# A change to a kernel

A Trainium2 kernel in raw Bass. Each change is traced through the code before it is run; then its result is given, and at the end why.

## The inputs

From the reference program:

~~~python
D_MODEL = 1024
BATCH = 1
SEQ = 256
DEPTH = 1
CTX_LEN = 256
GRID_W = 64
D_MIX = D_MODEL
HEAD_DIM = 64
D_POOL = D_MIX // 4
D_RWKV = (D_MIX - D_POOL) // 2
D_HGRN = D_MIX - D_POOL - D_RWKV
POOL_WINDOWS = (2, 4, 8, 16)
N_POOL_GROUPS = len(POOL_WINDOWS)
POOL_GROUP = D_POOL // N_POOL_GROUPS
H_RWKV = D_RWKV // HEAD_DIM
H_HGRN = D_HGRN // HEAD_DIM
LORA_W = 64
LORA_A = 64
N_DIR = 2
HGRN_CHUNK = 32
D_RWKV_IN = 3 * D_RWKV + N_DIR * (LORA_W + LORA_A)
D_IN = D_POOL + D_RWKV_IN + 2 * D_HGRN + N_DIR * D_HGRN + D_MIX
ALPHA = float((2 * DEPTH) ** 0.25)
BETA = float((8 * DEPTH) ** -0.25)
LN_EPS = 1e-5
GN_EPS = 64e-5
RMS_EPS = 1e-6
DEPTH_2 = 2
SB_HEADS = 8
FOX_HEADS = 8
DSA_HEADS = 8
DSA_KV_HEADS = 2
DSA_GROUP = DSA_HEADS // DSA_KV_HEADS
IDX_HEADS = 4
IDX_DIM = 64
BRANCH_WIDTH = SB_HEADS * HEAD_DIM
N_BRANCH = 3
D_FF = 4 * D_MODEL
ROPE_THETA = 500000.0
ROT_DIM = HEAD_DIM // 4
Q_BLOCK = 128
TOPK_MAX = 256
NORM_EPS = 1e-6
COL_TOTAL = sum(COL_SIZES)
def setup_inputs(seed=0):
    out = dict(first_inputs(seed))
    for name, value in second_inputs(seed + 1).items():
        if name != "x":
            out[name + "_2"] = value
    return out
def setup_inputs(seed=0):
    import zlib
    import numpy as np
    out = dict(_drawn_inputs(seed))
    spreads = {}
    factors = {'rwkv_a0': 4.52,
     'rwkv_gn_g': 3.821,
     'rwkv_gn_b': 5.895,
     'hgrn_norm_g': 3.7,
     'g_final_2': 7.443,
     'pool_scale': 3.165}
    for name, (base, spread) in spreads.items():
        noise = np.random.default_rng([zlib.crc32(name.encode()), seed]).standard_normal(out[name].shape)
        drawn = base * np.exp(spread * noise) if base else spread * noise
        out[name] = jnp.asarray(drawn.astype(out[name].dtype))
    for name, factor in factors.items():
        out[name] = (out[name] * factor).astype(out[name].dtype)
    return out
~~~

## The kernel

This version passes the check below. Parts that the changes do not touch are left out, as marked.

~~~python
from contextlib import ExitStack
import numpy as np
import concourse.bass as bass
from concourse import mybir
F32 = mybir.dt.float32
I32 = mybir.dt.int32
ALU = mybir.AluOpType
ACT = mybir.ActivationFunctionType
AX = mybir.AxisListType.X
P = 128
D = 1024
KT = D // P
T = 256
HALF = 64
MODC = 3 * D
N_RW = 384
JT = N_RW // P
D_IN = 4224
COLS2 = 7244
FF = 4 * D
LAYERS = 2
HEADS = 8
LN_EPS, GN_EPS, RMS_EPS, NORM_EPS = 1e-5, 64e-5, 1e-6, 1e-6
ALPHA = float(2 ** 0.25)
DECAY = float(np.exp(-0.5))
NEG = -1e38
TOPK = 64
TAKEN = -3e38
SLOTS = 3
NB = 8
CONST = {}
FIRST_CONST = 3 * P
def constants():
    parts, layer_parts = [], []
    def put(name, a, to=parts):
        CONST[name] = (sum(p.shape[1] for p in to), a.shape[1], to is layer_parts)
        to.append(np.asarray(a, np.float32))
# ... lines 38 to 43 left out
        up = (r // (2 * b) == c // (2 * b)) & (r // b % 2 == 0) & (c // b % 2 == 1)
# ... lines 45 to 49 left out
    for g, win in enumerate((2, 4, 8, 16)):
# ... lines 51 to 53 left out
        a = (row[:, None] == row[None, :]) & (x[:, None] >= lo[None, :]) & (x[:, None] <= hi[None, :])
        put(f"pool{g}", a / (hi - lo + 1)[None, :] - (r == c))
    s = np.concatenate([np.arange(P), np.arange(T)])[None, :]
    t = np.concatenate([np.arange(P)[:, None].repeat(P, 1), P + np.arange(P)[:, None].repeat(T, 1)], 1)
    put("strict", s < t, layer_parts)
    put("unstrict", s >= t, layer_parts)
    put("causal", np.where(s <= t, 0.0, NEG), layer_parts)
    put("keep", (np.arange(2 * T) % P != 0)[None, :].repeat(P, 0))
    k, m = r % HALF, c % HALF
    same = r // HALF == c // HALF
    put("rot", np.where(same & (m < 8) & (k == m + 8), -1.0, np.where(same & (m >= 8) & (m < 16) & (k == m - 8), 1.0, 0.0)),
        layer_parts)
    ch = np.arange(P) % HALF
    inv = np.float32(500000.0) ** (-(np.arange(0, 16, 2, dtype=np.float32)) / np.float32(16))
    put("freq", np.where(ch < 16, inv[ch % 8], 0.0)[:, None])
    return np.concatenate(parts, 1), np.concatenate(layer_parts, 1)
N_CONST, N_CONST2 = [x.shape[1] for x in constants()]
STACK_A = [("mod_b", 24), ("rwkv_w0", 6), ("rwkv_a0", 6), ("rwkv_k_k", 3), ("rwkv_k_a", 3), ("rwkv_r_k", 6),
           ("rwkv_gn_g", 3), ("rwkv_gn_b", 3), ("hgrn_lb_logits", 6), ("hgrn_norm_g", 3), ("pool_scale", 2),
           ("ln_g", 8), ("ln_b", 8), ("rwkv_shift", 33)]
STACK_B = [("g_mix_2", 16), ("g_mlp_2", 16), ("g_final_2", 8)]
ROWS_A = sum(n for _, n in STACK_A)
ROWS_B = sum(n for _, n in STACK_B)
COL = {}
for _n, (_name, _rows) in enumerate(STACK_A + STACK_B):
    COL[_name] = sum(n for _, n in (STACK_A + STACK_B)[:_n])
def rows_of(w, k0, k1, c0, c1):
    return w[k0 * P:k1 * P, c0:c1].rearrange("(k p) n -> p k n", p=P)
FIRST = ([("mod_w", 512 * n, 512 * n + 512) for n in range(6)]
# ... lines 83 to 85 left out
LAYER_IN = [[(0, 3080, 512)],
# ... lines 87 to 90 left out
N_IN = len(LAYER_IN)
LAYER_CHUNKS = N_IN + 3 + 2 + 8 + 8
assert LAYER_CHUNKS % SLOTS == 0
PIECES = [1] * len(FIRST) + [len(x) for x in LAYER_IN] + [1] * (LAYER_CHUNKS - N_IN)
def landed(n):
    return 16 * sum(PIECES[m] for m in range(n % SLOTS, n + 1, SLOTS))
SLOT_PER_LAYER = [16 * sum(PIECES[len(FIRST) + i] for i in range(LAYER_CHUNKS) if (len(FIRST) + i) % SLOTS == s)
                  for s in range(SLOTS)]
class Banks:
    def __init__(self, sem, name, plan, loops=0, first=0, banks=NB):
        self.plan, self.loops, self.first, self.banks = plan, loops, first, banks
        self.filled = sem(name + "_filled")
        self.emptied = {"A": sem(name + "_emptied_act"), "D": sem(name + "_emptied_dve")}
        self.at = {g: k for k, (g, _) in enumerate(plan) if g}
        self.n_filled = sum(1 for g, _ in plan if g)
        self.n_emptied = {e: sum(1 for g, x in plan if g and x == e) for e in "AD"}
        assert not loops or len(plan) % banks == 0
    def bank(self, g):
        return self.first + self.at[g] % self.banks
    def _full(self, g):
        return sum(1 for x, _ in self.plan[:self.at[g] + 1] if x)
    def _empty(self, g):
        e = self.plan[self.at[g]][1]
        return e, sum(1 for x, y in self.plan[:self.at[g] + 1] if x and y == e)
    def start(self, eng, which):
        if self.loops:
            sem, n = (self.filled, self.n_filled) if which == "P" else (self.emptied[which], self.n_emptied[which])
            eng.sem_inc(sem, n)
    def wait_filled(self, eng, g, it=0, before=0):
        n = self._full(g) + (0 if before or not self.loops else self.n_filled)
        eng.wait_ge(self.filled, it * self.n_filled + n)
    def wait_emptied(self, eng, g, it=0, before=0):
        e, n = self._empty(g)
        n += 0 if before or not self.loops else self.n_emptied[e]
        eng.wait_ge(self.emptied[e], it * self.n_emptied[e] + n)
    def wait_free(self, pe, g, it=0):
        k, before = self.at[g] - self.banks, 0
        while k < 0 or not self.plan[k][0]:
            if k < 0:
                if not self.loops or before:
                    return
                k, before = k + len(self.plan), 1
            else:
                k -= self.banks
        self.wait_emptied(pe, self.plan[k][0], it, before)
    def wait_all(self, eng):
        for e in "AD":
            if self.n_emptied[e]:
                eng.wait_ge(self.emptied[e], self.n_emptied[e] * (self.loops + 1 if self.loops else 1))
R_STEPS, H_STEPS = 13, 11
TURN = "RHHRHRHRHRHRHRHRHRHRHRRR"
def interleave(rwkv, hgrn):
    assert TURN.count("R") == R_STEPS and TURN.count("H") == H_STEPS
    for x in TURN:
        next(rwkv if x == "R" else hgrn)
    assert next(rwkv, None) is None and next(hgrn, None) is None
def padded(plan, banks=NB):
    return plan + [(None, None)] * (-len(plan) % banks)
PLAN_SETUP = ([("colsC", "D")] + [(f"mod{n}", "A") for n in range(4)] + [(f"xr{g}", "D") for g in range(4)]
              + [(f"mod{n}", "A") for n in range(4, 6)]
              + [("colsA", "D"), ("colsB", "D"), ("modT", "D")] + [(f"xt{k}", "A") for k in range(KT)]
              + [(f"fh{t}", "A") for t in range(12)] + [(f"u{t}", "D") for t in range(11)]
              + [("pv0", "D"), ("pv1", "D")] + [(f"g{n}", "A") for n in range(4)]
              + [(f"pool{n}", "A") for n in range(2)] + [(f"pmix{n}", "D") for n in range(2)])
H_BANKS, R_BANKS = 3, 5
PLAN_HGRN = padded([x for d in range(2) for x in
                    [(f"itok{d}", "A")] + [(f"diag{h}{d}", "D") for h in range(2)]
                    + [(f"lev{l}{h}{d}", "D") for l in range(7) for h in range(2)]
                    + [(f"cross{h}{d}", "A") for h in range(2)] + [ (f"ktok{d}", "A"), (f"state{d}", "D"), (f"o{d}", "D")]], H_BANKS)
PLAN_LORA = [(f"{x}{d}{j}", "A") for d in range(2) for j in range(JT) for x in ("w", "a")]
def plan_rwkv(d):
    p = [(f"kk{d}", "A"), (f"bonus{d}", "D"), (f"ktok{d}", "A"), (f"btok{d}", "A"), (f"vtok{d}", "A")]
    p += [(f"{x}{g}{d}", "D") for x in ("lbT", "lb", "lk", "ak", "ab") for g in range(2)]
    for l in range(1, 7):
        p += [(f"w{l}{g}{d}", "A") for g in range(2)]
        for g in range(2):
            p += [(f"x{l}{g}{d}", "D")] + ([(f"xt{l}{g}{d}", "D")] if l < 6 else [])
    for c in range(4):
        p += [(f"rhs{c}{d}", "A"), (f"u{c}{d}", "A")] + ([(f"y{c}{d}", "D")] if c >= 2 else [])
        p += [(f"s{c}{d}", "D")] if c < 3 else []
    return p
PLAN_RWKV = padded(plan_rwkv(0) + plan_rwkv(1), R_BANKS)
PLAN_READ = ([(f"ysum{n}", "D") for n in range(2)] + [(f"osq{n}", "A") for n in range(2)]
             + [(f"yvar{n}", "A") for n in range(2)] + [(f"wo{k}", "D") for k in range(KT)] + [("lnsum", "D"), ("lnvar", "A")])
DOTS = ((0, (0, 1, 2, 3)), (1, (0, 1)), (1, (2, 3)))
STEPS = [("B", h) for h in range(HEADS)] + [("A", h) for h in range(HEADS)] + [("C", h) for h in range(HEADS)]
def plan_layer():
# ... lines 178 to 191 left out
    p += [(f"br{b}{n}", "D") for b in range(3) for n in range(4)] + [(f"out{n}", "D") for n in range(4)] + [("ss2", "A")]
    p += [(f"up{n}", "A") for n in range(16)] + [(f"dn{n}", "D") for n in range(8)]
    return padded(p)
PLAN_LAYER = plan_layer()
PLAN_END = [("ssf", "A")] + [(f"fin{m}{n}", "A") for m in range(2) for n in range(2)]
def build(nc, a, out, first=True, second=True, dump=None):
    ctx = ExitStack()
    with ctx:
        sems = {}
        def sem(name):
            if name not in sems:
                sems[name] = ctx.enter_context(nc.semaphore(name))
            return sems[name]
        arena = ctx.enter_context(nc.sbuf_tensor("arena", [P, 207 * 256], F32))
        top = [0]
        def take(n, shape=None):
            v = arena[:, top[0]:top[0] + n]
            top[0] += n
            assert top[0] <= 207 * 256, top[0]
            if shape:
                names = "abcd"[:len(shape)]
                v = v.rearrange("p (" + " ".join(names) + ") -> p " + " ".join(names),
                                **{x: s for x, s in zip(names, shape)})
            return v
        psum = ctx.enter_context(nc.psum_tensor("psum", [P, NB, 512], F32))
# ... lines 217 to 224 left out
        EPS = [LN_EPS, GN_EPS, RMS_EPS, 1e-12]
        base = top[0]
        def eps(x):
            return epsc[:, EPS.index(x):EPS.index(x) + 1]
        def cst(name):
            o, n, of_layers = CONST[name]
            return (const2 if of_layers else const)[:, o:o + n]
        def cst_int(name):
            return cst(name).bitcast(I32)
        def col(name, n=0):
            return cols[:, COL[name] + n:COL[name] + n + 1]
# ... lines 236 to 258 left out
        sa = take(12 * 512, (2, 6, 512))
        lq, lk, li, pi, se = take(T), take(512), take(512), take(512), take(512)
        ql, kl = take(2 * T, (2, T)), take(2 * T, (2, T))
        acc = take(512, (4, P))
        cross = take(2 * P, (2, P))
        itok, ktok = take(512, (4, P)), take(2 * P, (2, P))
# ... lines 265 to 270 left out
        slot1 = ring[:, 1].rearrange("p k n -> p (k n)").rearrange("p (u t) -> p u t", t=P)
        nlb, akm, abm, rkt, rbt, rvt = [slot1[:, n:n + k] for n, k in ((0, 8), (8, 4), (12, 4), (16, 4), (20, 4), (24, 4))]
        rrhs, ru, rs, stmp = [slot1[:, n] for n in range(28, 32)]
        xi, xti, ww, lkm = [ring[:, 2, 2 * n:2 * n + 2, :].rearrange("p a b -> p (a b)").rearrange("p (u t) -> p u t", t=P)
                            for n in range(4)]
        e1, e2, mid = take(4), take(4), take(4)
        end_first = top[0]
        txw = rl
        sqr = rlkv[:, 0:JT * T]
        sqo, yc, rsd, rso = [v.rearrange("p a b -> p (a b)")[:, 0:JT * T] for v in (xi, xti, ww, lkm)]
        top[0] = share
        x4 = take(4 * D, (4, D))
# ... lines 283 to 286 left out
        assert top[0] > share + (JT * T + 9 * 512)
        xt = take(KT * 512, (KT, 512))
        pv = take(2 * T, (2, T))
        pooled = take(2 * T, (2, T))
# ... lines 291 to 319 left out
        fc, fe, fs, fn = [take(T) for _ in range(4)]
        fct = take(16, (2, 8))
        qcr, qir = yy[:, 0:4], yy[:, 4:6]
        top_attn = top[0]
        top[0] = work0
        sq = take(KT * T, (KT, T))
        assert top[0] <= top_attn
        hff = arena[:, base + KT * T:base + KT * T + 32 * T].rearrange("p (k t) -> p k t", t=T)
        assert KT * T + 32 * T <= (2 * KT + 36) * T
        fin = arena[:, base + KT * T:base + KT * T + 2 * D].rearrange("p (m n) -> p m n", m=2)
        setup = Banks(sem, "setup", PLAN_SETUP)
        hg = Banks(sem, "hgrn", PLAN_HGRN, JT, R_BANKS, H_BANKS)
        lora = Banks(sem, "lora", PLAN_LORA)
        rw = Banks(sem, "rwkv", PLAN_RWKV, JT, 0, R_BANKS)
        rd = Banks(sem, "read", PLAN_READ)
        ly = Banks(sem, "layer", PLAN_LAYER, LAYERS)
        en = Banks(sem, "end", PLAN_END)
        s_slot = [sem(f"slot{s}_landed") for s in range(SLOTS)]
        s_used = sem("chunks_used")
        s_const = sem("constants_landed")
        s_tables = sem("tables_landed")
        s_in = sem("inputs_landed")
        s_out = sem("out_landed")
        def bank(b, g):
            return psum[:, b.bank(g), :]
        def flip(ap, d):
            v = ap.rearrange("p (s t) -> p s t", t=T)
            return v[:, :, ::-1] if d else v
        def pair(ap, n):
            return seqs(ap[:, bass.ds(n, 1), :].rearrange("p a t -> p (a t)"))
        def flat2_(ap):
            return ap.rearrange("p (u t) -> p u t", t=P)
        def ht_flat(k):
            return ht[:, k, :]
        def seqs(ap):
            return ap.rearrange("p (s t) -> p s t", t=T)
        def use_chunk(pe, n, l=0):
            s = n % SLOTS
            pe.wait_ge(s_slot[s], l * SLOT_PER_LAYER[s] + landed(n))
            return ring[:, s]
        def vars_of():
            return dict(xr=xr, ht=ht)
        N_SMALL = len(STACK_A) + len(STACK_B) + 5
        block = ctx.enter_context(nc.Block())
        @block.sync
        def _(sp):
            sp.dma_start(const[:, 0:FIRST_CONST], a["const"][:, 0:FIRST_CONST]).then_inc(s_const, 16)
            for n, (w, c0, c1) in enumerate(FIRST):
                if not first:
                    sp.sem_inc(s_slot[n % SLOTS], 16)
                    if n == 1:
                        sp.dma_start(const[:, FIRST_CONST:], a["const"][:, FIRST_CONST:]).then_inc(s_tables, 16)
                    continue
                if n >= SLOTS:
                    sp.wait_ge(s_used, n - SLOTS + 1)
                if n == 16:
                    sp.wait_ge(sem("heads_done"), 1)
                sp.dma_start(ring[:, n % SLOTS, :, 0:c1 - c0], rows_of(a[w][0], 0, KT, c0, c1)).then_inc(
                    s_slot[n % SLOTS], 16)
                if n == 1:
                    sp.dma_start(const[:, FIRST_CONST:], a["const"][:, FIRST_CONST:]).then_inc(s_tables, 16)
            def chunk(l, i, pieces):
                n = len(FIRST) + i
                sp.wait_ge(s_used, l * LAYER_CHUNKS + n - SLOTS + 1)
                sp.sem_inc(sem("loads_begun"), 1)
                for dst, src in pieces:
                    sp.dma_start(dst, src).then_inc(s_slot[n % SLOTS], 16)
            def slot(i):
                return ring[:, (len(FIRST) + i) % SLOTS]
            def layer_row(w, l, rows, c0, c1, k0=0, k=KT):
                v = w.rearrange("l k n -> (l k) n")
                return v[bass.ds(l * rows + k0 * P, k * P), c0:c1].rearrange("(k p) n -> p k n", p=P)
# ... lines 392 to 447 left out
        def norm_sum(pe, take_bank, b, g, ready, l):
            v = take_bank(b, g, l)
            for k in range(KT):
                pe.wait_ge(sem(ready), l * KT + k + 1)
                mm = pe.matmul(v[:, 0:T], cst("ones"), sq[:, k, :], start=k == 0, stop=k == KT - 1)
            mm.then_inc(b.filled, 1)
        def rwkv_tensor(pe, j, d, take_bank, turn):
# ... lines 455 to 468 left out
            def scores(name, left, right, chunks=range(4)):
                for h in range(2):
                    b = take_bank(rw, f"{name}{h}{d}", j)
                    r = slice(h * HALF, (h + 1) * HALF)
                    for i, c in enumerate(chunks):
                        q = (i if right is rlr else c) * P
                        mm = pe.matmul(b[:, i * P:(i + 1) * P], left[r, c * P:(c + 1) * P], right[r, q:q + P], start=True, stop=True)
                    mm.then_inc(rw.filled, 1)
            scores("lbT", rla, pexc)
            scores("lb", pexc, rla)
            scores("lk", km, pexc)
            scores("ak", km, rlr, (2, 3))
            scores("ab", rla, rlr, (2, 3))
            yield
            def units(name, left, right, g):
                b = take_bank(rw, name, j)
                for u in range(4):
                    mm = pe.matmul(b[:, u * P:(u + 1) * P], left[:, 4 * g + u, :], right[:, 4 * g + u, :], start=True, stop=True)
                mm.then_inc(rw.filled, 1)
            for l in range(1, 7):
                for g in range(2):
                    rw.wait_emptied(pe, f"x{l - 1}{g}{d}" if l > 1 else f"lbT{g}{d}", j)
                    rw.wait_emptied(pe, f"xt{l - 1}{g}{d}" if l > 1 else f"lb{g}{d}", j)
                    units(f"w{l}{g}{d}", nlb, xi, g)
                for g in range(2):
                    rw.wait_emptied(pe, f"w{l}{g}{d}", j)
                    units(f"x{l}{g}{d}", xti, ww, g)
                    if l < 6:
                        units(f"xt{l}{g}{d}", ww, xti, g)
                yield
            rw.wait_emptied(pe, f"vtok{d}", j)
            rw.wait_emptied(pe, f"x61{d}", j)
            halves = [slice(h * HALF, (h + 1) * HALF) for h in range(2)]
            for c in range(4):
                b = take_bank(rw, f"rhs{c}{d}", j)
                for h, r in enumerate(halves):
                    pe.matmul(b[:, r], lkm[:, 4 * h + c, :], rvt[:, c, r], start=h == 0, stop=False, skip_group_check=True)
                if c:
                    rw.wait_emptied(pe, f"s{c - 1}{d}", j)
# ... lines 508 to 511 left out
                if c >= 2:
# ... lines 513 to 515 left out
                    for h, r in enumerate(halves):
                        pe.matmul(y[r, 0:P], rvt[:, c, r], akm[:, 2 * h + q, :], start=False, stop=False, skip_group_check=True)
                rw.wait_emptied(pe, f"rhs{c}{d}", j)
                for h, r in enumerate(halves):
                    mm = pe.matmul(u[:, r], xi[:, 4 * h + c, :], rrhs[:, r], start=True, stop=True)
                mm.then_inc(rw.filled, 1)
                if c < 3:
# ... lines 523 to 525 left out
                if c >= 2:
                    for h, r in enumerate(halves):
                        mm = pe.matmul(y[r, 0:P], ru[:, r], abm[:, 2 * h + q, :], start=False, stop=h == 1, skip_group_check=True)
                    mm.then_inc(rw.filled, 1)
                if c < 3:
                    pe.matmul(b[:, 0:P], rbt[:, c, :], ru, start=False, stop=True).then_inc(rw.filled, 1)
                yield
        def hgrn_tensor(pe, j, d, take_bank, turn):
# ... lines 534 to 538 left out
            def pair_scores(g, keys, queries):
                for h in range(2):
                    b = take_bank(hg, f"{g}{h}{d}", j)
                    r = slice(h * HALF, (h + 1) * HALF)
                    for m in range(2):
                        mm = pe.matmul(b[:, m * P:(m + 1) * P], keys[r, m * P:(m + 1) * P],
                                       queries[r, m * P:(m + 1) * P], start=True, stop=True)
                    mm.then_inc(hg.filled, 1)
            pe.wait_ge(sem("h_level_ready"), j * 18 + d * 9 + 1)
            pair_scores("diag", lk[:, T:2 * T], lq)
            yield
            for l in range(7):
                pe.wait_ge(sem("h_level_ready"), j * 18 + d * 9 + l + 1)
                pair_scores(f"lev{l}", kl[:, l % 2], ql[:, l % 2])
                yield
            pe.wait_ge(sem("h_level_ready"), j * 18 + d * 9 + 8)
            for h in range(2):
                b = take_bank(hg, f"cross{h}{d}", j)
                r = slice(h * HALF, (h + 1) * HALF)
                pe.matmul(b[:, 0:P], kl[r, 1, 0:P], ql[r, 1, P:2 * P], start=True, stop=True).then_inc(hg.filled, 1)
            yield
            pe.wait_ge(sem("h_level_ready"), j * 18 + d * 9 + 9)
            b = take_bank(hg, f"ktok{d}", j)
            for c in range(2):
                mm = turn(b[:, c * P:(c + 1) * P], kl[:, 0, c * P:(c + 1) * P])
            mm.then_inc(hg.filled, 1)
            hg.wait_emptied(pe, f"ktok{d}", j)
# ... lines 566 to 572 left out
            b = take_bank(hg, f"o{d}", j)
            pe.matmul(b[:, 0:T], hstate, ql[:, 0], start=True, stop=False, skip_group_check=True)
            for h in range(2):
                r = slice(h * HALF, (h + 1) * HALF)
                pe.matmul(b[r, 0:P], itok[:, 2, r], acc[:, 2 * h, :], start=False, stop=False, skip_group_check=True)
                pe.matmul(b[r, P:2 * P], itok[:, 2, r], cross[:, h, :], start=False, stop=False, skip_group_check=True)
                mm = pe.matmul(b[r, P:2 * P], itok[:, 3, r], acc[:, 2 * h + 1, :], start=False, stop=h == 1,
                               skip_group_check=True)
            mm.then_inc(hg.filled, 1)
# ... lines 582 to 586 left out
            def tiles(g, w, cs, src=ht, ks=KT, ready=None):
                b = take_bank(ly, g, l)
                for i, c in enumerate(cs):
                    for k in range(ks):
                        if ready and i == 0:
                            pe.wait_ge(sem(ready), l * KT + k + 1)
                        mm = pe.matmul(b[:, i * T:(i + 1) * T], w[:, k, c:c + P], src[:, k, :], start=k == 0, stop=k == ks - 1)
                mm.then_inc(ly.filled, 1)
            def tokens(g, w, c, n, m=None):
                b = take_bank(ly, g, l)
                for i, mm_ in enumerate((0, 1) if m is None else (m,)):
                    for k in range(KT):
                        mm = pe.matmul(b[:, i * n:(i + 1) * n], ht[:, k, mm_ * P:(mm_ + 1) * P], w[:, k, c:c + n],
                                       start=k == 0, stop=k == KT - 1)
                mm.then_inc(ly.filled, 1)
# ... lines 602 to 666 left out
                def gate_tile(k0, k1):
                    for k in range(k0, k1):
                        mm = pe.matmul(gate[:, 0:T], w[:, k, i % 4 * P:(i % 4 + 1) * P], ht[:, k, :], start=k == 0, stop=k == KT - 1)
                    return mm
# ... lines 671 to 725 left out
        def _(pe):
            ident, ones, blocks = cst("ident"), cst("ones"), cst("blocks")
            def used():
                pe.drain().then_inc(s_used, 1)
            def take_bank(b, g, it=0):
                b.wait_free(pe, g, it)
                return bank(b, g)
            def turn(dst, src):
                n = src.shape[0]
                return pe.transpose(dst, src, ident[0:n, 0:n])
            def parameter_columns():
                pe.wait_ge(s_in, 16 * N_SMALL)
                for g, st, n in (("colsA", stackA, ROWS_A), ("colsB", stackB, ROWS_B)):
                    turn(take_bank(setup, g)[:, 0:n], st[0:n, :]).then_inc(setup.filled, 1)
            def raw_latent():
                pe.wait_ge(sem("x_landed"), 32)
                for g in range(4):
                    b = take_bank(setup, f"xr{g}")
                    for k in range(2):
                        for m in range(2):
                            o = k * T + m * P
                            mm = turn(b[:, o:o + P], x4[:, 2 + m, (2 * g + k) * P:(2 * g + k + 1) * P])
                    mm.then_inc(setup.filled, 1)
# ... lines 749 to 751 left out
            if first:
# ... lines 753 to 775 left out
                def project(g, w, c0, n0=0, n1=512):
                    b = take_bank(setup, g)
                    for k in range(KT):
                        if g == "fh0":
                            setup.wait_emptied(pe, f"xt{k}")
                        mm = pe.matmul(b[:, n0:n1], w[:, k, c0:c0 + P], xt[:, k, n0:n1], start=k == 0, stop=k == KT - 1)
                    return mm
# ... lines 783 to 899 left out
        def norm_scalar(act, b, g, squares, l, done, emptied, wait):
            act.activation(rsq[:, 0:1], one_, ACT.Sqrt)
            for k in range(KT):
                wait(k)
                act.activation(sq[:, k, :], xr[:, k, :], ACT.Square)
                done(squares)
            b.wait_filled(act, g, l)
            emptied(b, act.activation(rsq, bank(b, g)[:, 0:T], ACT.Sqrt, bias=eps(NORM_EPS), scale=1.0 / D))
        def layer_scalar(act, l, copy, done, emptied):
            def out_of(g, dst, scale=1.0, n=2):
                ly.wait_filled(act, g, l)
                b = bank(ly, g)
                src = b[:, 0:n * T]
                emptied(ly, copy(dst, src.rearrange("p (a t) -> p a t", a=n) if n == 2 else src, scale))
            norm_scalar(act, ly, "ss1", "squares1", l, done, emptied, lambda k: ly.wait_emptied(act, f"dn{k}", l, before=1))
            out_of("qc0", qcr[:, 0:2])
            out_of("qc1", qcr[:, 2:4])
# ... lines 917 to 932 left out
            act.wait_ge(sem("queries_cleared"), 1)
            for x, dst, scale in (("qa", qa, 1.0), ("ka", ka, 1.0), ("va", va, 1.0), ("qb", qb, 0.125), ("kb", kb, 1.0), ("vb", vb, 1.0)):
                if x == "va":
                    for n, (m, hs) in enumerate(DOTS):
# ... lines 937 to 941 left out
                for n in range(2):
                    if x[0] == "v":
                        ly.wait_filled(act, f"{x}{n}", l)
                        emptied(ly, copy(dst[:, n, :], bank(ly, f"{x}{n}")))
                    elif x[0] == "q":
                        ly.wait_filled(act, f"{x}{n}", l)
                        for par in range(2):
                            r = slice(par * HALF, (par + 1) * HALF)
                            ins = copy(dst[r, 4 * n + par:4 * n + 4:2], bank(ly, f"{x}{n}")[r].rearrange("p (a t) -> p a t", a=2), scale)
                        emptied(ly, ins)
                    else:
                        out_of(f"{x}{n}", dst[:, 2 * n:2 * n + 2], scale)
            def weights_out(i):
                ly.wait_filled(act, f"wT{i}", l)
                emptied(ly, copy(wt[:, i % 2, :], bank(ly, f"wT{i}")[:, 0:384]))
            def values_out(i):
                kind, h = STEPS[i]
                ly.wait_filled(act, f"o{i}", l)
                r = slice(h % 2 * HALF, h % 2 * HALF + HALF)
                emptied(ly, copy(br[r, "ABC".index(kind), h // 2, :], bank(ly, f"o{i}")[r, 0:T]))
            for i in range(len(STEPS) + 1):
# ... lines 963 to 984 left out
                if i:
                    values_out(i - 1)
            norm_scalar(act, ly, "ss2", "squares2", l, done, emptied, lambda k: ly.wait_emptied(act, f"out{k // 2}", l))
            for n in range(16):
                ly.wait_filled(act, f"up{n}", l)
                emptied(ly, act.activation(hff[:, 2 * n:2 * n + 2, :], bank(ly, f"up{n}").rearrange("p (a t) -> p a t", a=2), ACT.Relu))
        def rwkv_scalar(act, j, d, copy, done, emptied):
            if d:
# ... lines 993 to 1016 left out
            done(f"r_decays{d}")
            for g, dst in (("ktok", rkt), ("btok", rbt), ("vtok", rvt)):
                rw.wait_filled(act, f"{g}{d}", j)
                emptied(rw, copy(dst.rearrange("p c t -> p (c t)"), bank(rw, f"{g}{d}")))
            yield
            yield
# ... lines 1023 to 1033 left out
        def hgrn_scalar(act, j, d, copy, done, emptied):
# ... lines 1035 to 1038 left out
            act.sem_inc(sem("turns_begun"), 1)
            act.activation(flip(lk, d), pair(hz, 3 * d + j), ACT.Sigmoid, scale=-1.0)
            act.activation(flip(pi, d), pair(hz, 3 * d + j), ACT.Sigmoid)
            copy(flip(li, d), pair(hi, j))
            copy(flip(lq, d), pair(hq, j))
            done(f"h_loaded{d}")
            hg.wait_filled(act, f"itok{d}", j)
# ... lines 1046 to 1058 left out
        def _(act):
            def copy(dst, src, scale=1.0):
                return act.activation(dst, src, ACT.Copy, scale=scale)
            def done(name):
                act.drain().then_inc(sem(name), 1)
            def emptied(b, ins):
                ins.then_inc(b.emptied["A"], 1)
            def angles():
                act.wait_ge(sem("angles_ready"), 1)
                act.activation(sin, ht_flat(0), ACT.Sin)
                act.activation(cos, ht_flat(1), ACT.Sin)
                done("rotary_ready")
# ... lines 1071 to 1075 left out
            if first:
# ... lines 1077 to 1087 left out
                for k in range(KT):
                    setup.wait_filled(act, f"xt{k}")
                    b = bank(setup, f"xt{k}")
                    for s in range(2):
                        ins = act.activation(xt[:, k, s * T:(s + 1) * T], b[:, s * T:(s + 1) * T], ACT.Identity,
                                             bias=modc[:, k, 1 - s:2 - s], scale=modc[:, KT + k, 1 - s:2 - s])
                    emptied(setup, ins)
# ... lines 1095 to 1135 left out
                done("y_squared")
                for x, dst, e, ready in (("osq", rso, RMS_EPS, "o_scales"), ("yvar", rsd, GN_EPS, "y_scales")):
                    for n, k in ((0, 2), (1, 1)):
                        rd.wait_filled(act, f"{x}{n}")
                        emptied(rd, act.activation(dst[:, 2 * n * T:(2 * n + k) * T], bank(rd, f"{x}{n}")[:, 0:k * T], ACT.Ln,
                                                   bias=eps(e), scale=1.0 / HALF))
                    act.drain()
                    act.activation(dst, dst, ACT.Exp, scale=-0.5)
                    done(ready)
                act.wait_ge(sem("ln_centred"), 1)
# ... lines 1146 to 1151 left out
            if second:
# ... lines 1153 to 1156 left out
                norm_scalar(act, en, "ssf", "squares_f", 0, done, emptied,
                            lambda k: ly.wait_emptied(act, f"dn{k}", LAYERS, before=1))
                for m in range(2):
                    for n in range(2):
                        en.wait_filled(act, f"fin{m}{n}")
                        emptied(en, copy(fin[:, m, n * 512:(n + 1) * 512], bank(en, f"fin{m}{n}")))
        def normed(dve, gain, fence, done, ready):
            dve.reciprocal(rsq, rsq)
            fence()
            for k in range(KT):
                dve.scalar_tensor_tensor(ht[:, k, :], xr[:, k, :], gain[:, k:k + 1], rsq, ALU.mult, ALU.mult)
                done(ready)
        def first_vector(dve, done, emptied, bc, fence, held):
# ... lines 1170 to 1186 left out
            dve.tensor_scalar(lbc[:, :, 0:1], lbw.unsqueeze(2), 0.0, None, ALU.max)
            fence()
            dve.tensor_scalar(lbc[:, :, 1:2], lbc[:, :, 0:1], -1.0, 1.0, ALU.mult, ALU.add)
            dve.wait_ge(sem("rotary_ready"), 1)
            for t in range(11):
                setup.wait_filled(dve, f"u{t}")
                b, u = seqs(bank(setup, f"u{t}")), seqs(us[:, t, :])
                if t < JT:
                    b, u = b[:, 1:2], u[:, 1:2]
                dve.tensor_scalar(u, b, col("rwkv_shift", 11 + t), None, ALU.mult)
                fence()
                dve.scalar_tensor_tensor(u[:, :, 1:], b[:, :, :T - 1], col("rwkv_shift", t), u[:, :, 1:], ALU.mult, ALU.add)
                fence()
                emptied(setup, dve.scalar_tensor_tensor(u[:, :, :T - 1], b[:, :, 1:], col("rwkv_shift", 22 + t), u[:, :, :T - 1],
                                                        ALU.mult, ALU.add))
            done("shifted")
            for m in range(2):
                setup.wait_filled(dve, f"pv{m}")
                emptied(setup, dve.tensor_copy(pv[:, m, :], bank(setup, f"pv{m}")[:, 0:T]))
            for n in range(2):
                setup.wait_filled(dve, f"pmix{n}")
                emptied(setup, dve.scalar_tensor_tensor(mix[:, n, :], bank(setup, f"pmix{n}")[:, 0:T], col("pool_scale", n),
                                                        mix[:, n, :], ALU.mult, ALU.mult))
            for n, name in enumerate(("rwkv_k_k", "rwkv_k_a", "rwkv_k_a")):
                dve.tensor_copy(rc[:, :, n:n + 1], cols[:, COL[name]:COL[name] + JT].unsqueeze(2))
            for d in range(2):
                o = COL["rwkv_r_k"] + JT * d
                dve.tensor_copy(rc[:, :, 3 + d:4 + d], cols[:, o:o + JT].unsqueeze(2))
            fence()
            dve.tensor_scalar(rc[:, :, 2:3], rc[:, :, 2:3], -1.0, 1.0, ALU.mult, ALU.add)
            for v in (nlb, lkm, akm, abm):
                dve.memset(v, 0.0)
            fence()
            rw.start(dve, "D")
            hg.start(dve, "D")
            with dve.Fori(0, JT) as j:
                for d in range(2):
                    interleave(rwkv_vector(dve, j, d, done, emptied, bc, fence, held),
                               hgrn_vector(dve, j, d, done, emptied, bc, fence, held))
            rw.wait_all(dve)
            done("heads_done")
            yflat, bflat = yacc.rearrange("p j t -> p (j t)"), bon.rearrange("p j t -> p (j t)")
            for n, k in ((0, 2), (1, 1)):
                rd.wait_filled(dve, f"ysum{n}")
                r = slice(2 * n * T, (2 * n + k) * T)
                emptied(rd, dve.scalar_tensor_tensor(yc[:, r], bank(rd, f"ysum{n}")[:, 0:k * T], -1.0 / HALF, yflat[:, r], ALU.mult, ALU.add))
            done("y_centred")
            dve.tensor_scalar(xr, xr, ALPHA, None, ALU.mult)
            dve.wait_ge(sem("o_scales"), 1)
            dve.tensor_tensor(rso, rso, oacc.rearrange("p j t -> p (j t)"), ALU.mult)
            fence()
            for jj in range(JT):
                dve.scalar_tensor_tensor(mix[:, 5 + jj, :], rso[:, jj * T:(jj + 1) * T], col("hgrn_norm_g", jj), mix[:, 5 + jj, :],
                                         ALU.mult, ALU.mult)
            done("o_mixed")
            dve.wait_ge(sem("y_scales"), 1)
            dve.tensor_tensor(yc, yc, rsd, ALU.mult)
            fence()
            for jj in range(JT):
                r = slice(jj * T, (jj + 1) * T)
                dve.tensor_scalar(yc[:, r], yc[:, r], col("rwkv_gn_g", jj), col("rwkv_gn_b", jj), ALU.mult, ALU.add)
            fence()
            dve.tensor_tensor(yc, yc, bflat, ALU.add)
            fence()
            dve.tensor_tensor(mix[:, 2:5, :], mix[:, 2:5, :], yc.rearrange("p (j t) -> p j t", t=T), ALU.mult)
            done("y_mixed")
            for k in range(KT):
                rd.wait_filled(dve, f"wo{k}")
                emptied(rd, dve.scalar_tensor_tensor(xr[:, k, :], bank(rd, f"wo{k}")[:, 0:T], modc[:, 2 * KT + k, 0:1], xr[:, k, :],
                                                     ALU.mult, ALU.add))
            rd.wait_filled(dve, "lnsum")
            fence()
            emptied(rd, dve.scalar_tensor_tensor(xr, bc(bank(rd, "lnsum")[:, 0:T], KT), -1.0 / D, xr, ALU.mult, ALU.add))
            done("ln_centred")
            rd.wait_emptied(dve, "lnvar")
            dve.reciprocal(rl[:, 0:T], rl[:, 0:T])
            fence()
            dve.tensor_tensor(xr, xr, bc(rl[:, 0:T], KT), ALU.mult)
            fence()
            for k in range(KT):
                dve.tensor_scalar(xr[:, k, :], xr[:, k, :], col("ln_g", k), col("ln_b", k), ALU.mult, ALU.add)
            done("residual_ready")
        def hgrn_vector(dve, j, d, done, emptied, bc, fence, held):
            dve.tensor_copy(lbp, lbc[:, bass.ds(3 * d + j, 1), :].rearrange("p a b -> p (a b)"))
            dve.wait_ge(sem(f"h_loaded{d}"), j + 1)
            dve.memset(se, 1.0)
            fence()
            dve.tensor_scalar(pi, pi, lbp[:, 1:2], lbp[:, 0:1], ALU.mult, ALU.add)
            dve.tensor_scalar(lk, lk, lbp[:, 1:2], None, ALU.mult)
            fence()
            def operands(l):
                s = l % 2
                tok = slice(T, 2 * T) if l < 8 else slice(0, T)
                dve.tensor_tensor(ql[:, s], lq, pi[:, T:2 * T], ALU.mult)
                dve.tensor_tensor(kl[:, s], lk[:, tok], se[:, tok], ALU.mult)
                done("h_level_ready")
            operands(0)
            for h in range(2):
                hg.wait_filled(dve, f"diag{h}{d}", j)
                emptied(hg, dve.tensor_tensor(acc[:, 2 * h:2 * h + 2], flat2_(bank(hg, f"diag{h}{d}")[:, 0:T]),
                                              bc(cst("ident"), 2), ALU.mult))
            yield
            for l in range(8):
                n = 1 << l
                pv_ = pi.rearrange("p (n h b) -> p n h b", h=2, b=n)
                sv_ = se.rearrange("p (n h b) -> p n h b", h=2, b=n)
                blocks = T // n
                end = pv_[:, :, 1, n - 1:n].to_broadcast([P, blocks, n])
                dve.tensor_tensor(sv_[:, :, 0, :], sv_[:, :, 0, :], end, ALU.mult)
                fence()
                end = pv_[:, :, 0, n - 1:n].to_broadcast([P, blocks, n])
                dve.tensor_tensor(pv_[:, :, 1, :], pv_[:, :, 1, :], end, ALU.mult)
                fence()
                operands(l + 1)
                if l < 7:
                    for h in range(2):
                        held(hg, f"lev{l}{h}{d}", j)
                        emptied(hg, dve.copy_predicated(acc[:, 2 * h:2 * h + 2], bc(cst_int(f"up{l}"), 2),
                                                        flat2_(bank(hg, f"lev{l}{h}{d}")[:, 0:T])))
                yield
            hg.wait_filled(dve, f"state{d}", j)
            emptied(hg, dve.tensor_tensor(hstate, bank(hg, f"state{d}")[:, 0:P], cst("blocks"), ALU.mult))
            yield
            hg.wait_filled(dve, f"o{d}", j)
            o = oacc[:, bass.ds(j, 1), :].rearrange("p a t -> p (a t)")
            b = bank(hg, f"o{d}")[:, 0:T]
            if d == 0:
                emptied(hg, dve.tensor_copy(o, b))
            else:
                emptied(hg, dve.tensor_tensor(o, b[:, ::-1], o, ALU.add))
            fence()
            yield
        def rwkv_vector(dve, j, d, done, emptied, bc, fence, held):
            dve.tensor_copy(pc, rc[:, bass.ds(j, 1), :].rearrange("p a b -> p (a b)"))
            done(f"r_columns{d}")
            dve.wait_ge(sem(f"r_loaded{d}"), j + 1)
            dve.memset(rs, 0.0)
            done(f"r_state_zero{d}")
            dve.tensor_copy(xi, bc(cst("ident"), 8))
            dve.tensor_copy(xti, bc(cst("ident"), 8))
            dve.tensor_scalar(kkr, rlk, pc[:, 0:1], None, ALU.mult)
            dve.tensor_scalar(km, rla, pc[:, 1:2], pc[:, 2:3], ALU.mult, ALU.add)
            dve.tensor_tensor_scan(rl, cst("keep"), rsw, 0.0, ALU.mult, ALU.add)
            fence()
            dve.tensor_tensor(km, km, rlk, ALU.mult)
            dve.tensor_copy(mid, rl[:, HALF - 1::P])
            fence()
            rlv_ = rl.rearrange("p (c t) -> p c t", t=P)
            dve.tensor_tensor(rlv_, rlv_, mid.unsqueeze(2).to_broadcast([P, 4, P]), ALU.subtract)
            fence()
            dve.tensor_tensor(rsw, rl, rsw, ALU.subtract)
            done(f"r_cumulated{d}")
            yield
            dve.wait_ge(sem(f"r_norm{d}"), j + 1)
            dve.tensor_tensor(kkr, kkr, rn, ALU.mult)
            fence()
            dve.tensor_tensor(rla, kkr, rla, ALU.mult)
            dve.scalar_tensor_tensor(rn[:, 0:T], rlr, pc[:, 3 + d:4 + d], km[:, T:2 * T], ALU.mult, ALU.mult)
            fence()
            dve.wait_ge(sem(f"r_decays{d}"), j + 1)
            dve.tensor_tensor(pexc, kkr, pexc, ALU.mult)
            dve.tensor_tensor(km, km, pinv, ALU.mult)
            dve.scalar_tensor_tensor(rla, rla, -1.0, pinv, ALU.mult, ALU.mult)
            dve.tensor_tensor(rlr, rlr, pinc[:, T:2 * T], ALU.mult)
            dve.tensor_tensor(e1[:, 0:3], pinc[:, P - 1:3 * P:P], e2[:, 1:4], ALU.mult)
            done(f"r_operands{d}")
            rw.wait_filled(dve, f"bonus{d}", j)
            b = bank(rw, f"bonus{d}")[:, 0:T]
            o = bon[:, bass.ds(j, 1), :].rearrange("p a t -> p (a t)")
            if d == 0:
                emptied(rw, dve.tensor_tensor(o, b, rlv[:, T:2 * T], ALU.mult))
            else:
                emptied(rw, dve.tensor_tensor(kkr[:, 0:T], b, rlv[:, T:2 * T], ALU.mult))
                fence()
                dve.tensor_tensor(o, kkr[:, 0:T][:, ::-1], o, ALU.add)
            yield
            def put(dst, mask, g):
                n = dst.shape[1]
                return dve.copy_predicated(dst, bc(cst_int(mask), n), flat2_(bank(rw, g)[:, 0:n * P]))
            for g in range(2):
                held(rw, f"lbT{g}{d}", j)
                emptied(rw, put(xi[:, 4 * g:4 * g + 4], "up0", f"lbT{g}{d}"))
            for g in range(2):
                held(rw, f"lb{g}{d}", j)
                put(nlb[:, 4 * g:4 * g + 4], "after", f"lb{g}{d}")
                emptied(rw, put(xti[:, 4 * g:4 * g + 4], "down0", f"lb{g}{d}"))
            for g in range(2):
                held(rw, f"lk{g}{d}", j)
                emptied(rw, put(lkm[:, 4 * g:4 * g + 4], "before", f"lk{g}{d}"))
            for name, dst in (("ak", akm), ("ab", abm)):
                for g in range(2):
                    held(rw, f"{name}{g}{d}", j)
                    emptied(rw, put(dst[:, 2 * g:2 * g + 2], "upto", f"{name}{g}{d}"))
            yield
            for l in range(1, 7):
                for g in range(2):
                    fence()
                    held(rw, f"x{l}{g}{d}", j)
                    emptied(rw, put(xi[:, 4 * g:4 * g + 4], f"up{l}", f"x{l}{g}{d}"))
                    if l < 6:
                        held(rw, f"xt{l}{g}{d}", j)
                        emptied(rw, put(xti[:, 4 * g:4 * g + 4], f"down{l}", f"xt{l}{g}{d}"))
                yield
            for c in range(4):
                if c >= 2:
                    rw.wait_filled(dve, f"y{c}{d}", j)
                    b = bank(rw, f"y{c}{d}")[:, 0:P]
                    q = c - 2 if d == 0 else 3 - c
                    o = yacc[:, bass.ds(j, 1), q * P:(q + 1) * P].rearrange("p a t -> p (a t)")
                    if d == 0:
                        emptied(rw, dve.tensor_copy(o, b))
                    else:
                        emptied(rw, dve.tensor_tensor(o, b[:, ::-1], o, ALU.add))
                if c < 3:
                    fence()
                    rw.wait_filled(dve, f"s{c}{d}", j)
                    dve.tensor_tensor(stmp, bank(rw, f"s{c}{d}")[:, 0:P], rs, ALU.add)
                    fence()
                    emptied(rw, dve.scalar_tensor_tensor(rs, stmp, e1[:, c:c + 1], cst("blocks"), ALU.mult, ALU.mult))
                yield
        def layer_vector(dve, l, done, emptied, bc, fence):
            for n, name in enumerate(("g_mix_2", "g_mlp_2")):
                dve.tensor_copy(gcol[:, n, :], cols[:, bass.ds(l * KT + COL[name], KT)])
            dve.tensor_copy(bcol[0:8], bf[0:8, bass.ds(l, 1)])
            done("bias_column_ready")
            ly.wait_emptied(dve, "ss1", l)
            normed(dve, gcol[:, 0, :], fence, done, "h1_ready")
            ly.wait_filled(dve, "wi", l)
            emptied(ly, dve.tensor_scalar(wi, bank(ly, "wi")[:, 0:8].rearrange("p (m h) -> p m h", h=4), 0.5, None, ALU.mult))
            dve.wait_ge(sem("const2_landed"), 16)
            dve.wait_ge(sem("queries_cleared"), 1)
            for g, x, n, dst in (("rqc0", qcr[:, 0:2], 2, qc[:, 0:4]), ("rqc1", qcr[:, 2:4], 2, qc[:, 4:8]), ("rkc", kc, 2, None),
                                 ("rqi", qir, 2, qi), ("rki", ki.unsqueeze(1), 1, None)):
                ly.wait_filled(dve, g, l)
                rt = rot_t[:, 0:n * T].rearrange("p (a t) -> p a t", t=T)
                emptied(ly, dve.tensor_tensor(rt, bank(ly, g)[:, 0:n * T].rearrange("p (a t) -> p a t", t=T), bc(sin, n), ALU.mult))
                dve.tensor_tensor(x, x, bc(cos, n), ALU.mult)
                fence()
                if dst is None:
                    dve.tensor_tensor(x, x, rt, ALU.add)
                else:
                    for par in range(2):
                        r = slice(par * HALF, (par + 1) * HALF)
                        dve.tensor_tensor(dst[r, par::2], x[r], rt[r], ALU.add)
                fence()
            done("roped")
# ... lines 1433 to 1532 left out
            for n in range(16):
                ly.wait_emptied(dve, f"up{n}", l)
                v = hff[:, 2 * n:2 * n + 2, :]
                dve.tensor_tensor(v, v, v, ALU.mult)
# ... lines 1537 to 1542 left out
        def _(dve):
            def done(name):
                dve.drain().then_inc(sem(name), 1)
            def emptied(b, ins):
                ins.then_inc(b.emptied["D"], 1)
            def bc(ap, n, where=1):
                v = ap.unsqueeze(where)
                shape = list(v.shape)
                shape[where] = n
                return v.to_broadcast(shape)
            fence = dve.drain
            def held(b, g, it):
                b.wait_filled(dve, g, it)
                dve.sem_inc(sem("groups_met"), 1)
# ... lines 1557 to 1587 left out
            fence()
            dve.tensor_scalar(turns, ang, float(0.5 / np.pi), None, ALU.mult)
            big = float(3 << 22)
            for x in (big, -big):
                fence()
                dve.tensor_scalar(turns, turns, x, None, ALU.add)
            two_pi_hi = 6.28125
            for x in (two_pi_hi, float(2 * np.pi - two_pi_hi)):
                fence()
                dve.scalar_tensor_tensor(ang, turns, -x, ang, ALU.mult, ALU.add)
# ... lines 1598 to 1601 left out
            fence()
            dve.tensor_scalar(turns, turns, -1.0, float(np.pi / 2), ALU.mult, ALU.add)
            done("angles_ready")
            setup.wait_filled(dve, "colsA")
# ... lines 1606 to 1609 left out
            if first:
                first_vector(dve, done, emptied, bc, fence, held)
            else:
                done("residual_ready")
            if second:
# ... lines 1615 to 1617 left out
                with dve.Fori(0, LAYERS) as l:
                    layer_vector(dve, l, done, emptied, bc, fence)
                en.wait_emptied(dve, "ssf")
                normed(dve, cols[:, COL["g_final_2"]:COL["g_final_2"] + KT], fence, done, "final_ready")
            done("finished")
    return nc
_INS = ["x", "c", "ctx", "c_ctx", "mod_w", "mod_b", "w_in", "rwkv_shift", "pool_w", "pool_scale", "rwkv_w0", "rwkv_w_up",
# ... lines 1625 to 1627 left out
def kernel(**inputs):
# ... lines 1629 to 1633 left out
    for name in _INS + ["const", "const2"]:
        arr = tables[name] if name in tables else np.ascontiguousarray(inputs[name])
        arrays[f"in_{name}"] = arr
        args[name] = nc.dram_tensor(f"in_{name}", arr.shape, mybir.dt.from_np(arr.dtype), kind="ExternalInput").ap()
    out = nc.dram_tensor("out_0", (1, T, D), F32, kind="ExternalOutput").ap()
# ... lines 1639 to 1642 left out
~~~

## The check

Each version is built for the chip and then run in the instruction-level simulator with its race detector on. The run must end, and the outputs must be finite and agree with the reference within bounds. A version can fail by a data race, a semaphore race, a deadlock, NaN or inf, wrong values, a read of memory that it has not written, or a refusal by the build. The simulator fills memory that was never written with NaN and refuses most reads of bytes that still belong to an earlier tile. The race detector takes semaphore waits and drains, with what follows from them, as order. Queue order serves between TensorE's matmuls and transposes, except in the row-tile case below; on another engine it does not order a compute instruction's write after an earlier compute instruction's read, whatever the distance. It also counts as data races, when nothing orders them, two engines on one PSUM bank and 32-partition quadrant, reads included; two matmuls from different row tiles of one tiling mode into one bank and quadrant; and two Pool instructions in which different Q7 cores both read or both write the same 16 partitions, the cores being counted from each operand's start partition. A wait on an engine's compute instruction covers its earlier compute instructions. Most reads of SBUF or PSUM bytes last written under another tensor's name are refused, padding included.

## Change 1, to the kernel above

~~~diff
--- before.py
+++ after.py
@@ -347,6 +347,10 @@
             return v[:, :, ::-1] if d else v
         def pair(ap, n):
             return seqs(ap[:, bass.ds(n, 1), :].rearrange("p a t -> p (a t)"))
+        def blocks_of(ap, l):
+            return ap.rearrange("p (n h b) -> p n h b", h=2, b=1 << l)
+        def columns_of(ap, l, half):
+            return ap.rearrange("p u (n h b) -> p u n h b", h=2, b=1 << l)[:, :, :, half, :]
         def flat2_(ap):
             return ap.rearrange("p (u t) -> p u t", t=P)
         def ht_flat(k):
@@ -1214,7 +1218,7 @@
                 dve.tensor_copy(rc[:, :, 3 + d:4 + d], cols[:, o:o + JT].unsqueeze(2))
             fence()
             dve.tensor_scalar(rc[:, :, 2:3], rc[:, :, 2:3], -1.0, 1.0, ALU.mult, ALU.add)
-            for v in (nlb, lkm, akm, abm):
+            for v in (nlb, lkm, akm, abm, ql, kl):
                 dve.memset(v, 0.0)
             fence()
             rw.start(dve, "D")
@@ -1277,8 +1281,13 @@
             def operands(l):
                 s = l % 2
                 tok = slice(T, 2 * T) if l < 8 else slice(0, T)
-                dve.tensor_tensor(ql[:, s], lq, pi[:, T:2 * T], ALU.mult)
-                dve.tensor_tensor(kl[:, s], lk[:, tok], se[:, tok], ALU.mult)
+                if l < 8:
+                    odd, even = (lambda v: blocks_of(v, l)[:, :, 1, :]), (lambda v: blocks_of(v, l)[:, :, 0, :])
+                    dve.tensor_tensor(odd(ql[:, s]), odd(lq), odd(pi[:, T:2 * T]), ALU.mult)
+                    dve.tensor_tensor(even(kl[:, s]), even(lk[:, tok]), even(se[:, tok]), ALU.mult)
+                else:
+                    dve.tensor_tensor(ql[:, s], lq, pi[:, T:2 * T], ALU.mult)
+                    dve.tensor_tensor(kl[:, s], lk[:, tok], se[:, tok], ALU.mult)
                 done("h_level_ready")
             operands(0)
             for h in range(2):
@@ -1301,8 +1310,9 @@
                 if l < 7:
                     for h in range(2):
                         held(hg, f"lev{l}{h}{d}", j)
-                        emptied(hg, dve.copy_predicated(acc[:, 2 * h:2 * h + 2], bc(cst_int(f"up{l}"), 2),
-                                                        flat2_(bank(hg, f"lev{l}{h}{d}")[:, 0:T])))
+                        emptied(hg, dve.copy_predicated(columns_of(acc[:, 2 * h:2 * h + 2], l, 1),
+                                                        bc(blocks_of(cst_int(f"up{l}"), l)[:, :, 1, :], 2),
+                                                        columns_of(flat2_(bank(hg, f"lev{l}{h}{d}")[:, 0:T]), l, 1)))
                 yield
             hg.wait_filled(dve, f"state{d}", j)
             emptied(hg, dve.tensor_tensor(hstate, bank(hg, f"state{d}")[:, 0:P], cst("blocks"), ALU.mult))
@@ -1360,6 +1370,9 @@
                 fence()
                 dve.tensor_tensor(o, kkr[:, 0:T][:, ::-1], o, ALU.add)
             yield
+            def put_columns(dst, mask, l, half, g):
+                return dve.copy_predicated(columns_of(dst, l, half), bc(blocks_of(cst_int(f"{mask}{l}"), l)[:, :, half, :], 4),
+                                           columns_of(flat2_(bank(rw, g)), l, half))
             def put(dst, mask, g):
                 n = dst.shape[1]
                 return dve.copy_predicated(dst, bc(cst_int(mask), n), flat2_(bank(rw, g)[:, 0:n * P]))
@@ -1382,10 +1395,10 @@
                 for g in range(2):
                     fence()
                     held(rw, f"x{l}{g}{d}", j)
-                    emptied(rw, put(xi[:, 4 * g:4 * g + 4], f"up{l}", f"x{l}{g}{d}"))
+                    emptied(rw, put_columns(xi[:, 4 * g:4 * g + 4], "up", l, 1, f"x{l}{g}{d}"))
                     if l < 6:
                         held(rw, f"xt{l}{g}{d}", j)
-                        emptied(rw, put(xti[:, 4 * g:4 * g + 4], f"down{l}", f"xt{l}{g}{d}"))
+                        emptied(rw, put_columns(xti[:, 4 * g:4 * g + 4], "down", l, 0, f"xt{l}{g}{d}"))
                 yield
             for c in range(4):
                 if c >= 2:
~~~

### Trace

1. Hunks in order.
- Helpers `blocks_of` (splits a free axis into n, 2, 2^l) and `columns_of` (the same behind a unit axis, one half kept).
- `first_vector`: the zeroing loop gains `ql` and `kl`, each [128, 2, 256].
- `operands(l)`: for l < 8, only odd blocks of `ql[:, s]` and even blocks of `kl[:, s]` are written. Level 8 stays whole.
- HGRN level merge: `copy_predicated` narrowed to odd column blocks of `acc`, mask and bank.
- `put_columns` added in `rwkv_vector`, 4 units wide.
- RWKV levels 1 to 6: `xi` merges odd columns with `up`, and below level 6 `xti` merges even columns with `down`. No semaphore, bank or plan changes.

2. Helper shapes. For `lq` (256 columns), l=0 gives [128,128,2,1], l=3 gives [128,16,2,8], l=7 gives [128,1,2,128]. Indexing the half leaves 128 columns each time. `lk[:, T:2*T]` and `se[:, T:2*T]` are also 256 wide. For P-wide masks, l=0 gives n=64, l=3 gives n=8, and l=6 gives n=1, b=64. All divide. The helpers sit in `build`'s scope, as `flip` does, so every caller sees them.

3. Do the masks lie wholly in the retained columns? The printed line is `up = (r // (2 * b) == c // (2 * b)) & (r // b % 2 == 0) & (c // b % 2 == 1)`. A true entry has an odd column block, which is half 1. At l=3, b=8, the true columns are 8-15, 24-31 and so on, exactly those of `columns_of(..., 3, 1)`. The line defining `down` is left out. Its use is on `xti`, filled from `xt{l}`, whose matmul is `units(..., ww, xti, g)` and whose operands are the transposed counterparts of the `x{l}` ones; half 0 fits a lower mask. The exact `down` expression cannot be read.

4. Are the three operands of the narrowed select alike and legal? HGRN: destination [128,2,n,b], data [128,2,n,b], mask [128,n,b] unsqueezed at axis 1 and broadcast to [128,2,n,b]. RWKV: 4 units, and `flat2_(bank(rw, g))` turns 512 columns into 4 units, matching `xi[:, 4*g:4*g+4]`. That is three free dimensions beside the partition. The mask's unit step of 0 keeps it from folding, while the n and b dimensions remain. The Trainium skill's SBUF page describes an operand as a start address with step/count pairs in a 4-D layout, partitions carried by dim 0; dim 0 steps one row here. Three free dimensions fit that. PSUM is read as fp32 by VectorE at 4-byte offsets, and only one tensor input is in PSUM, the mask and `acc` being in SBUF.

5. Does any level's matmul now use a column that was not written for that level? `pair_scores(f"lev{l}", kl[:, l % 2], ql[:, l % 2])` still streams all 256 columns. Contraction runs over partitions (channels), so output [s, t] depends only on key column s and query column t. The merge accepts s in an even block and t in an odd block, exactly the fresh columns. Example l=1: true pairs such as s=0,1 and t=2,3; `kl` columns 0,1 and `ql` columns 2,3 are freshly written. At l=6, s in 0-63 and t in 64-127 within each 128: also fresh. Token halves are scored separately, and 2^l up to 64 aligns with 128.

6. What fills the remaining columns on the first trip? At j=0, d=0, operands(0) writes odd `ql[:,0]` and even `kl[:,0]`, and operands(1) writes half of slot 1. The rest holds the zeros of the new memset, so no unwritten NaN enters a product. Later the rest holds those zeros or results of older levels, which were finite: `lq` or `lk` times products of sigmoid-derived gates. Unselected outputs are not copied.

7. Users outside the masked levels. `diag` reads `lk[:, T:2 * T]` and `lq` directly. `cross` reads `kl[r, 1, 0:P]` and `ql[r, 1, P:2 * P]` after level count 8, which is operands(7): with b=128 the even block is 0-127 and the odd block 128-255, precisely those. `ktok` reads all of `kl[:, 0]` and `o` all of `ql[:, 0]`; both follow operands(8), unchanged and whole, slot 0, with `ktok` gated by count 9. The state matmul's lines are left out; the visible `ktok` feeds it.

8. Does the RWKV merge lose updates? The old select changed only true-mask elements. The narrowed one visits all true columns of `up{l}`, so `xi` ends the same at l=1, 3 and 6. `xti` skips l=6 as before. Each `emptied` remains attached to one instruction per group, so counts stand.

9. Is slot reuse still ordered? operands(l+1) overwrites slot (l+1)%2, last read by lev(l-1). The previous trip executed `held(hg, f"lev{l-1}...")` for both h, a wait on PE completion. For l=0, slot 1 was last read by the previous pass's level 7 `cross`, before `o{d}`, on which DVE waited. For l=7, slot 0 was last read by lev6, held at l=6. The next pass's operands(0) follows the `o` wait. The new writes are subsets of the old bytes. `done` drains before raising `h_level_ready`, so PE sees them.

10. Can the new memsets trample live data? `ql`/`kl` lie above `share`, where `x4`, `xt`, `pv` and `pooled` also lie; exact offsets are left out. Before the memsets DVE waits `setup.wait_filled(dve, "pmix1")`, the last setup group. That wait covers all earlier PE reads of `x4` and `xt`, and `pmix` itself is PE's read of the pooled data. `pv` was written by DVE and read by PE earlier. ACT's `xt` writes are consumed by those PE groups. Loop-live buffers were already distinct from `ql`/`kl`, since the heads write both in full. The LoRA destination `sa` is a separate take. The loaders visible write `ring`, not this area. The overlap closes on visible lines, with left-out takes as residue.

11. Is the memset ordered before the first partial write? `fence()`, a DVE drain, follows the loop. PE's first read comes after `h_level_ready`. Within `operands`, reads of `pi` and `se` follow the same fences as before, over fewer bytes; the next trip's writes to `se` and `pi` come after the drain in `done`.

12. Weighing. No fault was reached. The riskiest new access is PE's full-width read of half-refreshed `ql`/`kl`; `for v in (nlb, lkm, akm, abm, ql, kl)` makes it initialised, and the column-wise independence with `up{l}` makes stale columns harmless. Residual doubt: the three-free-dimension predicated copy and the unseen overlay offsets. The forecast is a pass.

Verdict before the run: it passes the check (chance of passing: 88 in 100).

### Result

The version passed the check. It also gave the right result on a Trainium2 chip.

## Why change 1 passed

A near version read memory that it had not written, or went out of bounds:

~~~text
RuntimeError: Attempt to read data for sbuf tensor arena (id: 6) accessed memory that's partially uninitialized
~~~

From that version to this one:

~~~diff
--- before.py
+++ after.py
@@ -1219,5 +1219,5 @@
             fence()
             dve.tensor_scalar(rc[:, :, 2:3], rc[:, :, 2:3], -1.0, 1.0, ALU.mult, ALU.add)
-            for v in (nlb, lkm, akm, abm):
+            for v in (nlb, lkm, akm, abm, ql, kl):
                 dve.memset(v, 0.0)
             fence()
~~~

`operands(l)` for levels 0 to 7 now refreshes only odd blocks of `ql[:, s]` and even blocks of `kl[:, s]`. `pair_scores` still streams 128 columns per matmul, so the tensor engine also reads columns that no level has written yet. `for v in (nlb, lkm, akm, abm, ql, kl)` with `dve.memset(v, 0.0)` writes them first. The `fence()` after it and the drain inside `done("h_level_ready")` order this before any such matmul.

The near version differs only in lacking `ql, kl` there, and stops with "partially uninitialized" on `arena`. The message names no instruction. The likely read is an early `lev` matmul of the first pass, where operands(0) had filled only half of slot 0. The rule that reading unwritten bytes is refused comes from the check.

Values hold by the code: score [s, t] depends only on key column s and query column t. `up` requires `r // b % 2 == 0` and `c // b % 2 == 1`, so the merge takes only fresh keys and queries. `cross` reads `kl[r, 1, 0:P]` and `ql[r, 1, P:2 * P]`, the halves that operands(7) writes, and operands(8) writes slot 0 whole for `ktok` and `o`. Unselected scores are never copied, so the missing memset would probably not alter results on a chip (not run).

The trace in hindsight. Steps 5 and 6 decided it: stale columns reach only unselected scores, and the new memset covers the first trip. Step 7 closed the unmasked readers. Step 3 inferred `down{l}` from a left-out line, and step 10 rested on left-out buffer placement, including the reading of `sa` as the LoRA destination. The result settles both doubts for this program: the `down` columns give right values, and the early memset of `ql` and `kl` destroys nothing needed. It also settles that the predicated copy with three free dimensions builds and gives the right result on the chip.

To carry over. When a producer is narrowed to part of a buffer while its matmul still reads the whole, check that the remainder is written once before the first read and that every consumer discards or never reaches what comes from it.
